# Column-interleaved weight layout for the gate, branch, output and feed-forward matmuls, with matching strided stationary operands

A Trainium2 kernel in Tile, reviewed for correctness before it was run.

## The reference

~~~python
import math
import jax, jax.numpy as jnp
from jax import lax
import numpy as np
D_MODEL = 1024
BATCH = 1
SEQ = 256
DEPTH = 1
HEAD_DIM = 64
N_MOBA_HEADS = 8
N_FOX_HEADS = 8
MOBA_WIDTH = N_MOBA_HEADS * HEAD_DIM
FOX_WIDTH = N_FOX_HEADS * HEAD_DIM
MOBA_BLOCK = 256
MOBA_TOPK = 3
Q_CHUNK = 128
ROPE_THETA = 500000.0
ROPE_DIM = HEAD_DIM // 4
D_FF = 11 * D_MODEL // 4
CONV_WIDTH = 3
NORM_EPS = 1e-6
N_BRANCH = 2
NEG_INF = -1e30
IN_SPLITS = (MOBA_WIDTH, MOBA_WIDTH, MOBA_WIDTH, FOX_WIDTH, FOX_WIDTH, FOX_WIDTH, N_FOX_HEADS, N_BRANCH * D_MODEL)
IN_COLS = sum(IN_SPLITS)
kernel_name = "hybrid_moba_fox_gated_convffn"
def rms_norm(x, g):
    xf = x.astype(jnp.float32)
    y = xf * lax.rsqrt(jnp.mean(xf * xf, axis=-1, keepdims=True) + NORM_EPS)
    return (y * g.astype(jnp.float32)).astype(x.dtype)
def split_heads(t, n_heads):
    b, s, _ = t.shape
    return t.reshape(b, s, n_heads, HEAD_DIM).transpose(0, 2, 1, 3)
def merge_heads(t):
    b, h, s, d = t.shape
    return t.transpose(0, 2, 1, 3).reshape(b, s, h * d)
def partial_rope(x, pos):
    half = ROPE_DIM // 2
    inv_freq = jnp.power(ROPE_THETA, -jnp.arange(half, dtype=jnp.float32) * 2.0 / ROPE_DIM)
    ang = pos.astype(jnp.float32)[:, None] * inv_freq[None, :]
    cos, sin = jnp.cos(ang), jnp.sin(ang)
    xr = x[..., :ROPE_DIM].astype(jnp.float32)
    x1, x2 = xr[..., :half], xr[..., half:]
    rot = jnp.concatenate([x1 * cos - x2 * sin, x2 * cos + x1 * sin], axis=-1).astype(x.dtype)
    return jnp.concatenate([rot, x[..., ROPE_DIM:]], axis=-1)
def moba_attention(q, k, v):
    B, H, S, Dh = q.shape
    nb = -(-S // MOBA_BLOCK)
    pad = nb * MOBA_BLOCK - S
    nqc = S // Q_CHUNK
    scale = Dh ** -0.5
    kp = jnp.pad(k, ((0, 0), (0, 0), (0, pad), (0, 0)))
    vp = jnp.pad(v, ((0, 0), (0, 0), (0, pad), (0, 0)))
    kb = kp.reshape(B, H, nb, MOBA_BLOCK, Dh)
    vb = vp.reshape(B, H, nb, MOBA_BLOCK, Dh)
    k_mean = jnp.mean(kb, axis=3, dtype=jnp.float32)
    gate = jnp.einsum('bhsd,bhnd->bhsn', q.astype(jnp.float32), k_mean)
    pos = jnp.arange(S)
    q_blk = pos // MOBA_BLOCK
    fully_past = jnp.arange(nb)[None, :] < q_blk[:, None]
    gate = jnp.where(fully_past, gate, -jnp.inf)
    k_sel = min(MOBA_TOPK, nb)
    top_val, top_idx = lax.top_k(gate, k_sel)
    top_ok = jnp.isfinite(top_val)
    own = jnp.broadcast_to(q_blk[None, None, :, None], (B, H, S, 1)).astype(top_idx.dtype)
    sel_idx = jnp.concatenate([top_idx, own], axis=-1)
    sel_ok = jnp.concatenate([top_ok, jnp.ones((B, H, S, 1), dtype=bool)], axis=-1)
    ns = k_sel + 1
    def to_chunks(t):
        tail = t.shape[3:]
        t = t.reshape((B, H, nqc, Q_CHUNK) + tail)
        t = jnp.moveaxis(t, 2, 1)
        return t.reshape((B * nqc, H, Q_CHUNK) + tail)
    q_c = to_chunks(q)
    idx_c = to_chunks(sel_idx)
    ok_c = to_chunks(sel_ok)
    b_ids = jnp.repeat(jnp.arange(B), nqc)
    qpos_c = jnp.tile(pos.reshape(nqc, Q_CHUNK), (B, 1))
    head_ix = jnp.arange(H)[:, None, None]
    key_off = jnp.arange(MOBA_BLOCK)
    def step(args):
        b, qi, idx, ok, qp = args
        k_g = kb[b][head_ix, idx]
        v_g = vb[b][head_ix, idx]
        s = jnp.einsum('hcd,hcnld->hcnl', qi, k_g, preferred_element_type=jnp.float32) * scale
        kpos = idx[..., None] * MOBA_BLOCK + key_off
        mask = ok[..., None] & (kpos <= qp[None, :, None, None])
        s = jnp.where(mask, s, NEG_INF)
        p = jax.nn.softmax(s.reshape(H, Q_CHUNK, ns * MOBA_BLOCK), axis=-1)
        p = p.reshape(H, Q_CHUNK, ns, MOBA_BLOCK).astype(v_g.dtype)
        o = jnp.einsum('hcnl,hcnld->hcd', p, v_g, preferred_element_type=jnp.float32)
        return o.astype(qi.dtype)
    out = lax.map(step, (b_ids, q_c, idx_c, ok_c, qpos_c))
    out = out.reshape(B, nqc, H, Q_CHUNK, Dh)
    return jnp.moveaxis(out, 1, 2).reshape(B, H, S, Dh)
def forgetting_attention(q, k, v, log_f):
    B, H, S, Dh = q.shape
    nqc = S // Q_CHUNK
    scale = Dh ** -0.5
    c = jnp.cumsum(log_f, axis=-1)
    pos = jnp.arange(S)
    q_c = jnp.moveaxis(q.reshape(B, H, nqc, Q_CHUNK, Dh), 2, 0)
    c_c = jnp.moveaxis(c.reshape(B, H, nqc, Q_CHUNK), 2, 0)
    qpos_c = pos.reshape(nqc, Q_CHUNK)
    def step(args):
        qi, ci, qp = args
        s = jnp.einsum('bhcd,bhsd->bhcs', qi, k, preferred_element_type=jnp.float32) * scale
        s = s + ci[..., None] - c[:, :, None, :]
        s = jnp.where(pos[None, :] <= qp[:, None], s, NEG_INF)
        p = jax.nn.softmax(s, axis=-1).astype(v.dtype)
        o = jnp.einsum('bhcs,bhsd->bhcd', p, v, preferred_element_type=jnp.float32)
        return o.astype(qi.dtype)
    out = lax.map(step, (q_c, c_c, qpos_c))
    return jnp.moveaxis(out, 0, 2).reshape(B, H, S, Dh)
def causal_depthwise_conv(t, w, bias):
    kern = w.reshape(CONV_WIDTH, 1, w.shape[-1]).astype(t.dtype)
    y = lax.conv_general_dilated(t, kern, window_strides=(1,), padding=[(CONV_WIDTH - 1, 0)],
                                 dimension_numbers=('NWC', 'WIO', 'NWC'),
                                 feature_group_count=t.shape[-1])
    return y + bias.astype(t.dtype)
def setup_inputs(seed: int = 0) -> dict:
    key = jax.random.key(seed)
    ks = jax.random.split(key, 18)
    f32 = jnp.float32
    def nrm(k, shape, scale):
        return jax.random.normal(k, shape, f32) * scale
    def gain(k, shape):
        return 1.0 + 0.02 * jax.random.normal(k, shape, f32)
    return {
        "x": nrm(ks[0], (BATCH, SEQ, D_MODEL), 1.0),
        "attn_norm_g": gain(ks[1], (DEPTH, D_MODEL)),
        "w_in": nrm(ks[2], (DEPTH, D_MODEL, IN_COLS), D_MODEL ** -0.5),
        "b_forget": nrm(ks[3], (DEPTH, N_FOX_HEADS), 0.1),
        "b_gate": nrm(ks[4], (DEPTH, N_BRANCH, D_MODEL), 0.1),
        "moba_q_norm_g": gain(ks[5], (DEPTH, HEAD_DIM)),
        "moba_k_norm_g": gain(ks[6], (DEPTH, HEAD_DIM)),
        "fox_q_norm_g": gain(ks[7], (DEPTH, HEAD_DIM)),
        "fox_k_norm_g": gain(ks[8], (DEPTH, HEAD_DIM)),
        "w_branch_moba": nrm(ks[9], (DEPTH, MOBA_WIDTH, D_MODEL), MOBA_WIDTH ** -0.5),
        "w_branch_fox": nrm(ks[10], (DEPTH, FOX_WIDTH, D_MODEL), FOX_WIDTH ** -0.5),
        "w_out": nrm(ks[11], (DEPTH, D_MODEL, D_MODEL), D_MODEL ** -0.5),
        "ffn_norm_g": gain(ks[12], (DEPTH, D_MODEL)),
        "w_ffn_up": nrm(ks[13], (DEPTH, D_MODEL, 2 * D_FF), D_MODEL ** -0.5),
        "ffn_conv_w": nrm(ks[14], (DEPTH, CONV_WIDTH, D_FF), CONV_WIDTH ** -0.5),
        "ffn_conv_b": nrm(ks[15], (DEPTH, D_FF), 0.02),
        "w_ffn_down": nrm(ks[16], (DEPTH, D_FF, D_MODEL), D_FF ** -0.5),
    }
def reference(x, attn_norm_g, w_in, b_forget, b_gate, moba_q_norm_g, moba_k_norm_g,
              fox_q_norm_g, fox_k_norm_g, w_branch_moba, w_branch_fox, w_out,
              ffn_norm_g, w_ffn_up, ffn_conv_w, ffn_conv_b, w_ffn_down):
    B, S, D = x.shape
    pos = jnp.arange(S)
    bounds = []
    acc = 0
    for w in IN_SPLITS[:-1]:
        acc += w
        bounds.append(acc)
    for l in range(DEPTH):
        h = rms_norm(x, attn_norm_g[l])
        proj = jnp.einsum('bsd,de->bse', h, w_in[l])
        qa, ka, va, qb, kb, vb, f_logit, g_logit = jnp.split(proj, bounds, axis=-1)
        qa = partial_rope(rms_norm(split_heads(qa, N_MOBA_HEADS), moba_q_norm_g[l]), pos)
        ka = partial_rope(rms_norm(split_heads(ka, N_MOBA_HEADS), moba_k_norm_g[l]), pos)
        va = split_heads(va, N_MOBA_HEADS)
        o_a = merge_heads(moba_attention(qa, ka, va))
        qb = rms_norm(split_heads(qb, N_FOX_HEADS), fox_q_norm_g[l])
        kb = rms_norm(split_heads(kb, N_FOX_HEADS), fox_k_norm_g[l])
        vb = split_heads(vb, N_FOX_HEADS)
        log_f = jax.nn.log_sigmoid(f_logit.astype(jnp.float32) + b_forget[l].astype(jnp.float32))
        log_f = log_f.transpose(0, 2, 1)
        o_b = merge_heads(forgetting_attention(qb, kb, vb, log_f))
        br_a = jnp.einsum('bse,ed->bsd', o_a, w_branch_moba[l])
        br_b = jnp.einsum('bse,ed->bsd', o_b, w_branch_fox[l])
        gates = jax.nn.sigmoid(g_logit.astype(jnp.float32).reshape(B, S, N_BRANCH, D)
                               + b_gate[l].astype(jnp.float32)).astype(x.dtype)
        merged = gates[:, :, 0] * br_a + gates[:, :, 1] * br_b
        x = x + jnp.einsum('bsd,de->bse', merged, w_out[l])
        h2 = rms_norm(x, ffn_norm_g[l])
        up = jnp.einsum('bsd,df->bsf', h2, w_ffn_up[l])
        u, g = jnp.split(up, 2, axis=-1)
        g = causal_depthwise_conv(g, ffn_conv_w[l], ffn_conv_b[l])
        x = x + jnp.einsum('bsf,fd->bsd', jax.nn.silu(g) * u, w_ffn_down[l])
    return x
_drawn_inputs = setup_inputs
def setup_inputs(seed=0):
    import zlib
    import numpy as np
    out = dict(_drawn_inputs(seed))
    spreads = {}
    factors = {'attn_norm_g': 4.832,
     'b_forget': 3.153,
     'b_gate': 3.687,
     'moba_q_norm_g': 8.0,
     'moba_k_norm_g': 8.0,
     'fox_q_norm_g': 8.0,
     'fox_k_norm_g': 8.0,
     'ffn_norm_g': 4.056,
     'ffn_conv_b': 5.646}
    for name, (base, spread) in spreads.items():
        noise = np.random.default_rng([zlib.crc32(name.encode()), seed]).standard_normal(out[name].shape)
        drawn = base * np.exp(spread * noise) if base else spread * noise
        out[name] = __import__('jax').numpy.asarray(drawn.astype(out[name].dtype))
    for name, factor in factors.items():
        out[name] = (out[name] * factor).astype(out[name].dtype)
    return out
~~~

## The kernel before

This version passed the check below.

~~~python
from contextlib import ExitStack
import numpy as np
import concourse.bass as bass
import concourse.tile as tile
from concourse import mybir
from concourse._compat import with_exitstack
F32 = mybir.dt.float32
F32R = mybir.dt.float32r
BF16 = mybir.dt.bfloat16
AF = mybir.ActivationFunctionType
ALU = mybir.AluOpType
AX = mybir.AxisListType
PSUM = bass.MemoryType.PSUM
DRAM = bass.MemoryType.DRAM
P = 128
S = 256
NT = 2
D = 1024
KT = D // P
HD = 64
NH = 8
W4 = 512
DFF = 2816
NF = DFF // P
EPS = 1e-6
BIG = 1e30
HALF = 8
RB, HB, AHEAD = 3, 6, 5
NWARM = 9
GAPS = (128, 192)
XCUT = {0: [slice(0, 1)], 1: [slice(1, 2)], 2: [slice(2, 4)], 4: [slice(4, 6)], 6: [slice(6, 8)]}
C_G2, C_BG, C_CW, C_CB, C_QG, C_BF, C_GR = 0, 8, 24, 90, 112, 116, 124
C_END = 156
@with_exitstack
def decoder_block(ctx, tc, a, out):
    nc = tc.nc
    sb = ctx.enter_context(tc.tile_pool(name="sb", bufs=1))
    ps = ctx.enter_context(tc.tile_pool(name="ps", bufs=1, space=PSUM))
    dr = ctx.enter_context(tc.tile_pool(name="dr", bufs=1, space=DRAM))
    ctx.enter_context(tc.manual_schedule(engines={mybir.EngineType.PE}))
    def T(shape, tag, bufs=1, dt=F32):
        return sb.tile(shape, dt, tag=tag, bufs=bufs, name=tag)
    def bank():
        return ps.tile([P, 512], F32, tag="bank", bufs=8, name="bank")
    def gap(tag, n):
        nc.gpsimd.memset(T([P, n // 4], tag), 0.0)
    gap("gap0", GAPS[0])
    for tag in ("whi", "wlo"):
        T([P, 1024], tag, HB, F32R)
    gap("gap1", GAPS[1])
    for tag in ("xh", "xl", "oh", "ol"):
        T([P, KT, S], tag, 1, F32R)
    for tag in ("qT", "kT", "aT"):
        T([P, 4, S], tag, 1, F32R)
    nc.scalar.preload_act_table_set("natural_log_exp_and_others")
    chunks = [("qkv", m, h) for m in range(6) for h in range(2)]
    chunks += [("wg", c) for c in range(KT)]
    chunks += [("wb", c) for c in range(4)]
    chunks += [("wo", c) for c in range(4)]
    for j in range(NF // 2):
        chunks += [("wu", 2 * j), ("wu", 2 * j + 1)]
        if j > 0:
            chunks.append(("wd", j - 1))
    chunks.append(("wd", NF // 2 - 1))
    pos = {c: i for i, c in enumerate(chunks)}
    split = {}
    state = {"next": 0, "raw": None}
    def load(upto):
        while state["next"] <= min(upto, 2 * len(chunks) - 1):
            i, h = divmod(state["next"], 2)
            c = chunks[i]
            n = 2 if i < 2 else 1
            if h == 0:
                w = 512 if i < 2 else 1024 if i == 2 else 2048
                src = a[c[0]]
                for j in c[1:]:
                    src = src[j]
                raw = state["raw"] = T([P, 2048], "raw", RB)
                for j in range(2048 // w):
                    if i < 2:
                        for k in XCUT.get(4 * i + j, ()):
                            load_x(k)
                    nc.sync.dma_start(raw[:, j * w:(j + 1) * w], src[:, j * w:(j + 1) * w])
            raw = state["raw"][:, h * 1024:(h + 1) * 1024]
            hi = T([P, 1024], "whi", HB, F32R)
            lo = T([P, 1024], "wlo", HB, F32R)
            w = 1024 // n
            for j in range(n):
                s = slice(j * w, (j + 1) * w)
                if i < 2:
                    split_x(2 * (2 * i + h) + j)
                nc.scalar.activation(hi[:, s], raw[:, s], AF.Copy)
                nc.vector.tensor_tensor(lo[:, s], raw[:, s], hi[:, s].bitcast(F32), op=ALU.subtract)
            split[c, h] = (hi, lo)
            state["next"] += 1
    def use(c, h):
        load(2 * pos[c] + h + AHEAD)
        return split.pop((c, h))
    sm = T([P, C_END], "sm")
    g1 = T([P, KT], "g1")
    nc.scalar.dma_start(g1, a["g1"])
    def col(c, n=1):
        return sm[:, c:c + n]
    xT = T([P, KT, S], "xT")
    xh = T([P, KT, S], "xh", 1, F32R)
    xl = T([P, KT, S], "xl", 1, F32R)
    def load_x(k):
        nc.sync.dma_start(xT[:, k], a["xT"][:, k])
    def split_x(k):
        g = g1[:, k:k + 1]
        if k == 0:
            nc.vector.tensor_scalar_mul(xh[:, k], xT[:, k], g)
        else:
            nc.scalar.activation(xh[:, k], xT[:, k], AF.Copy, scale=g)
        nc.vector.scalar_tensor_tensor(xl[:, k], xT[:, k], g, xh[:, k].bitcast(F32), op0=ALU.mult, op1=ALU.subtract)
    warm = T([P, 512], "sq", 2, BF16)
    nc.vector.memset(warm, 0.0)
    wp = bank()
    for j in range(NWARM):
        nc.tensor.matmul(wp, warm[:, 0:P], warm, start=True, stop=True)
    load(3)
    nc.sync.dma_start(sm, a["smalls"])
    ones1 = T([P, 1], "ones1")
    nc.vector.memset(ones1, 1.0)
    xsq = []
    for j in range(2):
        q = T([P, 4, S], "qn", 2)
        xsq.append(q)
        nc.scalar.activation(q, xT[:, 4 * j:4 * j + 4], AF.Square)
    xss = T([P, 3, 512], "bias")
    nc.gpsimd.tensor_tensor(xss[:, 0], xsq[0][:, 0:2].rearrange("p k t -> p (k t)"), xsq[0][:, 2:4].rearrange("p k t -> p (k t)"), op=ALU.add)
    nc.gpsimd.tensor_tensor(xss[:, 1], xsq[1][:, 0:2].rearrange("p k t -> p (k t)"), xsq[1][:, 2:4].rearrange("p k t -> p (k t)"), op=ALU.add)
    nc.gpsimd.tensor_tensor(xss[:, 2], xss[:, 0], xss[:, 1], op=ALU.add)
    nc.gpsimd.tensor_tensor(xss[:, 0, 0:S], xss[:, 2, 0:S], xss[:, 2, S:2 * S], op=ALU.add)
    load(7)
    cst = T([P, 840], "cst")
    nc.sync.dma_start(cst, a["consts"])
    ident = cst[:, 0:128]
    tri = cst[:, 128:256]
    ones = cst[:, 256:384]
    mask3 = cst[:, 384:768]
    cos2 = cst[:, 768:832].rearrange("p (t c) -> p t c", t=NT)
    sel = cst[:, 832:840]
    wfr = T([P, KT, NH], "wfr")
    nc.sync.dma_start(wfr, a["wf"])
    def rsqrt_mean(dst, ss, n, shape, tag, bufs=2):
        w = T([P, 3] + shape, tag, bufs)
        v, y, t = w[:, 0], w[:, 1], w[:, 2]
        nc.vector.tensor_scalar(v, ss, 1.0 / n, EPS, op0=ALU.mult, op1=ALU.add)
        nc.scalar.activation(t, v, AF.Ln)
        nc.scalar.activation(y, t, AF.Exp, scale=-0.5)
        nc.vector.scalar_tensor_tensor(t, v, -0.5, y, op0=ALU.mult, op1=ALU.mult)
        nc.vector.tensor_tensor(t, t, y, op=ALU.mult)
        nc.vector.scalar_tensor_tensor(dst, t, 1.5, y, op0=ALU.add, op1=ALU.mult)
    rs = T([P, NT], "rs")
    rope = []
    def norm1():
        ssp = bank()
        for t in range(NT):
            nc.tensor.matmul(ssp[:, t:t + 1], xss[:, 0, t * P:(t + 1) * P], ones1, start=True, stop=True)
        rsqrt_mean(rs, ssp[:, 0:NT], D, [NT], "rsv")
        for i in range(2):
            gr = sm[:, C_GR + 16 * i:C_GR + 16 * (i + 1)][:, None, :].to_broadcast([P, NT, 16])
            rc = T([P, NT, 16], f"rc{i}")
            rsn = T([P, NT, 16], f"rsn{i}")
            nc.vector.tensor_tensor(rc, cos2[:, :, 0:16], gr, op=ALU.mult)
            nc.vector.tensor_tensor(rsn, cos2[:, :, 16:32], gr, op=ALU.mult)
            rope.append((rc, rsn))
    V = T([P, NT, 2 * W4], "V")
    def project(m, pt, h):
        for hh in range(2):
            wh, wl = use(("qkv", m, h), hh)
            for k2 in range(2):
                k = 4 * h + 2 * hh + k2
                rh, rl = wh[:, k2 * 512:(k2 + 1) * 512], wl[:, k2 * 512:(k2 + 1) * 512]
                for i, (lhs, rhs) in enumerate(((xh, rh), (xh, rl), (xl, rh))):
                    for t in range(NT):
                        nc.tensor.matmul(pt[t], lhs[:, k, t * P:(t + 1) * P], rhs, start=(k == 0 and i == 0), stop=(k == KT - 1 and i == 2))
    def finish_v(pt, m):
        for t in range(NT):
            nc.scalar.activation(V[:, t, m * W4:(m + 1) * W4], pt[t], AF.Copy, scale=rs[:, t:t + 1])
    def finish_qk(pt, br, isk):
        qn = T([P, NT, NH, HD], "qn", 2)
        ss = T([P, NT, NH], "ss", 2)
        for t in range(NT):
            sq = T([P, W4], "sq", 2)
            nc.scalar.activation(sq, pt[t], AF.Square, scale=rs[:, t:t + 1])
            nc.vector.tensor_reduce(ss[:, t], sq.rearrange("p (h d) -> p h d", h=NH), axis=AX.X, op=ALU.add)
        f = T([P, NT, NH], "qf", 2)
        rsqrt_mean(f.rearrange("p t h -> p (t h)"), ss.rearrange("p t h -> p (t h)"), HD, [NT * NH], "qfv")
        for t in range(NT):
            nc.vector.tensor_scalar(f[:, t], f[:, t], rs[:, t:t + 1], 1.0 if isk else -HD ** -0.5, op0=ALU.mult, op1=ALU.mult)
            nc.vector.tensor_tensor(qn[:, t], pt[t].rearrange("p (h d) -> p h d", h=NH),
                                    f[:, t, :, None].to_broadcast([P, NH, HD]), op=ALU.mult)
        if br == 0:
            rc, rsn = rope[isk]
            p1 = T([P, NT, NH, 16], "p1", 1)
            p2 = T([P, NT, NH, 16], "p2", 1)
            x16 = qn[:, :, :, 0:16]
            nc.vector.tensor_tensor(p1, x16, rc[:, :, None, :].to_broadcast([P, NT, NH, 16]), op=ALU.mult)
            nc.vector.tensor_tensor(p2, x16, rsn[:, :, None, :].to_broadcast([P, NT, NH, 16]), op=ALU.mult)
            nc.vector.tensor_tensor(qn[:, :, :, 0:8], p1[:, :, :, 0:8], p2[:, :, :, 8:16], op=ALU.add)
            nc.vector.tensor_tensor(qn[:, :, :, 8:16], p1[:, :, :, 8:16], p2[:, :, :, 0:8], op=ALU.add)
        return qn
    qT = T([P, 4, S], "qT")
    kT = T([P, 4, S], "kT")
    halves = (slice(0, HD), slice(HD, P))
    def turn_qk(qn, br, isk):
        g = col(C_QG + 2 * br + isk)
        tp = banks()
        for t in range(NT):
            for b in range(4):
                for h, r in enumerate(halves):
                    src = qn[r, t, 2 * b:2 * b + 2].rearrange("p h d -> p (h d)")
                    nc.tensor.transpose(tp[h][:, (4 * t + b) * HD:(4 * t + b + 1) * HD], src, ident[r, r])
        dst = (kT if isk else qT).rearrange("p b (t h c) -> p h t b c", t=NT, h=2)
        for h in range(2):
            src = tp[h].rearrange("p (t b c) -> p t b c", t=NT, b=4)
            if h == 0:
                nc.scalar.activation(dst[:, h], src, AF.Copy, scale=g)
            else:
                nc.vector.tensor_scalar_mul(dst[:, h], src, g)
    bias = T([P, NH, 384], "bias")
    cc = T([P, NT, NH], "cc")
    fg = {}
    def forget_a():
        wfg = T([P, KT, 32], "wfg")
        nc.gpsimd.memset(wfg, 0.0)
        nc.vector.tensor_tensor(wfg[:, :, 0:NH], wfr, g1[:, :, None].to_broadcast([P, KT, NH]), op=ALU.mult)
        fp = bank()
        for k in range(KT):
            r = slice(32 * (k % 4), 32 * (k % 4 + 1))
            nc.tensor.matmul(fp[r, :S], wfg[:, k], xT[:, k], start=(k < 4), stop=(k >= 4))
        fs = T([P, 2, 384], "pT", 4)[:, 0, 0:S]
        nc.vector.tensor_copy(fs, fp[:, :S])
        fg["fs"] = fs
    def forget_b():
        fs = fg["fs"]
        ft = bank()
        for t in range(NT):
            nc.tensor.matmul(ft[:, t * NH:(t + 1) * NH], fs[:, t * P:(t + 1) * P], sel, start=True, stop=True)
        z = T([P, NT, NH], "z")
        for t in range(NT):
            nc.vector.scalar_tensor_tensor(z[:, t], ft[:, t * NH:(t + 1) * NH], rs[:, t:t + 1], col(C_BF, NH), op0=ALU.mult, op1=ALU.add)
        az = T([P, NT, NH], "az")
        nc.scalar.activation(az, z, AF.Abs)
        e = T([P, NT, NH], "ez")
        nc.scalar.activation(e, az, AF.Exp, scale=-1.0)
        u = T([P, NT, NH], "uz")
        nc.vector.tensor_scalar_add(u, e, 1.0)
        l = T([P, NT, NH], "lz")
        nc.scalar.activation(l, u, AF.Ln)
        d = T([P, NT, NH], "dz")
        nc.vector.scalar_tensor_tensor(d, u, -1.0, e, op0=ALU.add, op1=ALU.subtract)
        r = T([P, NT, NH], "rz")
        nc.vector.reciprocal(r, u)
        nc.vector.tensor_tensor(d, d, r, op=ALU.mult)
        nc.vector.tensor_tensor(l, l, d, op=ALU.subtract)
        lf = T([P, NT, NH], "lf")
        nc.vector.scalar_tensor_tensor(lf, z, 0.0, l, op0=ALU.min, op1=ALU.subtract)
        fg["lf"] = lf
    def forget_c():
        lf = fg["lf"]
        cp = bank()
        nc.tensor.matmul(cp[:, 0:8], tri, lf[:, 0], start=True, stop=True)
        nc.tensor.matmul(cp[:, 8:16], ones, lf[:, 0], start=True, stop=False)
        nc.tensor.matmul(cp[:, 8:16], tri, lf[:, 1], start=False, stop=True)
        nc.vector.tensor_copy(cc, cp[:, 0:16].rearrange("p (t h) -> p t h", t=NT))
    def forget_d():
        ctp = bank()
        for t in range(NT):
            nc.tensor.transpose(ctp[:8, t * P:(t + 1) * P], cc[:, t], ident)
        cT = T([P, 2, 384], "pT", 4)[:NH, 0, 0:S]
        nc.vector.tensor_copy(cT, ctp[:8, :S])
        cd = dr.tile([NH, S], F32, name="cd")
        nc.scalar.dma_start(cd, cT)
        cB = T([P, NH, S], "raw", RB)
        nc.scalar.dma_start(cB, bass.AP(tensor=cd.tensor, offset=cd.offset, ap=[[0, P], [S, NH], [1, S]]))
        fg["cB"] = cB
    def forget_bias():
        for j, (kb, t) in enumerate([(0, 0), (0, 1), (1, 1)]):
            dst = bias[:, :, j * P:(j + 1) * P]
            nc.vector.tensor_tensor(dst, fg["cB"][:, :, kb * P:(kb + 1) * P], cc[:, t, :, None].to_broadcast([P, NH, P]), op=ALU.subtract)
            if j != 1:
                nc.vector.tensor_tensor(dst, dst, mask3[:, None, 0:128].to_broadcast([P, NH, P]), op=ALU.add)
    oh = T([P, KT, S], "oh", 1, F32R)
    ol = T([P, KT, S], "ol", 1, F32R)
    probs = {}
    last_exp = []
    def scores(br, pairs):
        sps = [banks() for _ in pairs]
        for t in range(NT):
            ts, us = slice(t * P, (t + 1) * P), slice(0, (t + 1) * P)
            for pair, sp in zip(pairs, sps):
                for j, r in enumerate(halves):
                    nc.tensor.matmul(sp[j][:, t * P:t * P + (t + 1) * P], qT[r, pair, ts], kT[r, pair, us], start=True, stop=True)
        for pair, sp in zip(pairs, sps):
            softmax(br, pair, sp)
    def softmax(br, pair, sps):
        s = T([P, 2, 384], "s", 4)
        nm = T([P, 2, 2], "nm", 4)
        l = T([P, 2, 2], "l", 4)
        for j in range(2):
            h = 2 * pair + j
            sp = sps[j]
            for i, c in enumerate((slice(0, 128), slice(128, 384))):
                nc.vector.tensor_tensor_reduce(s[:, j, c], sp[:, c], mask3[:, c] if br == 0 else bias[:, h, c],
                                               scale=1.0, scalar=3e38, op0=ALU.add, op1=ALU.min, accum_out=nm[:, j, i:i + 1])
            for i, c in enumerate((slice(0, 128), slice(128, 384))):
                last_exp[:] = [nc.scalar.activation(s[:, j, c], s[:, j, c], AF.Exp, scale=-1.0, bias=nm[:, j, i:i + 1], accum_out=l[:, j, i:i + 1])]
        r = T([P, 2, 2], "r", 4)
        nc.vector.reciprocal(r, l)
        for j in range(2):
            for i, c in enumerate((slice(0, 128), slice(128, 384))):
                nc.vector.tensor_scalar_mul(s[:, j, c], s[:, j, c], r[:, j, i:i + 1])
        probs[br, pair] = s
    def turn(br, pair):
        s = probs.pop((br, pair))
        pT = T([P, 2, 384], "pT", 4)
        tp = banks()
        for j in range(2):
            for b in range(3):
                for h, r in enumerate(halves):
                    nc.tensor.transpose(tp[h][:, (3 * j + b) * HD:(3 * j + b + 1) * HD], s[r, j, b * P:(b + 1) * P], ident[r, r])
        dst = pT.rearrange("p j (b h c) -> p h j b c", b=3, h=2)
        for h in range(2):
            nc.scalar.activation(dst[:, h], tp[h][:, 0:384].rearrange("p (j b c) -> p j b c", j=2, b=3), AF.Copy)
        probs[br, pair] = pT
    def values(br):
        for pp in range(2):
            op = bank()
            for i, c in enumerate((slice(0, 256), slice(256, 384))):
                for q in range(2):
                    pair = 2 * pp + q
                    for j, r in enumerate(halves):
                        vc = br * W4 + (2 * pair + j) * HD
                        nc.tensor.matmul(op[r, q * S + i * P:(q + 1) * S], V[:, i, vc:vc + HD], probs[br, pair][:, j, c],
                                         start=(i == 0 and q == 0), stop=(i == 1 and q == 1))
            b = slice(4 * br + 2 * pp, 4 * br + 2 * pp + 2)
            o2 = op.rearrange("p (b t) -> p b t", b=2)
            nc.scalar.activation(oh[:, b], o2, AF.Copy)
            nc.vector.tensor_tensor(ol[:, b], o2, oh[:, b].bitcast(F32), op=ALU.subtract)
    gates = T([P, KT, 2, S], "gates")
    rsB = T([P, S], "rsB")
    def rs_row():
        rp = bank()
        for t in range(NT):
            nc.tensor.matmul(rp[:, t * P:(t + 1) * P], rs[:, t:t + 1].to_broadcast([P, P]), ident, start=True, stop=True)
        nc.vector.tensor_copy(rsB, rp[:, 0:S])
    def twin(kind, c, dst, mh, ml):
        for h in range(2):
            wh, wl = use((kind, c), h)
            for i in range(2):
                o = dst[:, i * S:(i + 1) * S]
                for k4 in range(4):
                    k = 4 * h + k4
                    w = slice(k4 * 256 + i * P, k4 * 256 + (i + 1) * P)
                    nc.tensor.matmul(o, wh[:, w], mh[:, k], start=(k == 0 and i == 0), stop=False)
                    nc.tensor.matmul(o, wh[:, w], ml[:, k], start=False, stop=False)
                    nc.tensor.matmul(o, wl[:, w], mh[:, k], start=False, stop=(k == KT - 1 and i == 1))
    def gate(c):
        gp = bank()
        twin("wg", c, gp, xh, xl)
        nc.vector.tensor_tensor(gates[:, c], gp.rearrange("p (b t) -> p b t", b=2), rsB[:, None, :].to_broadcast([P, 2, S]), op=ALU.mult)
    def gate_sigmoid(c):
        for br in range(2):
            i = nc.scalar.activation(gates[:, c, br], gates[:, c, br], AF.Sigmoid, bias=col(C_BG + br * KT + c))
            after(i, last_exp[0])
    def after(i, j):
        tc.add_manual_dep(i.ins, j.ins.name, mybir.DependencyInfo(mybir.DependencyClass.NoSync, mybir.DependencyReason.DATA), reason="order")
    def banks():
        return [bank() for _ in range(NT)]
    pq, pk, pv = banks(), banks(), banks()
    project(0, pq, 0)
    project(0, pq, 1)
    project(1, pk, 0)
    norm1()
    rs_row()
    forget_a()
    qn = finish_qk(pq, 0, 0)
    project(1, pk, 1)
    kn = finish_qk(pk, 0, 1)
    project(2, pv, 0)
    forget_b()
    turn_qk(qn, 0, 0)
    project(2, pv, 1)
    turn_qk(kn, 0, 1)
    finish_v(pv, 0)
    pq, pk, pv = banks(), banks(), banks()
    project(3, pq, 0)
    forget_c()
    scores(0, (0, 1))
    project(3, pq, 1)
    qn = finish_qk(pq, 1, 0)
    forget_d()
    scores(0, (2, 3))
    project(4, pk, 0)
    turn(0, 0)
    turn(0, 1)
    project(4, pk, 1)
    kn = finish_qk(pk, 1, 1)
    turn(0, 2)
    turn(0, 3)
    turn_qk(qn, 1, 0)
    project(5, pv, 0)
    forget_bias()
    values(0)
    project(5, pv, 1)
    turn_qk(kn, 1, 1)
    finish_v(pv, 1)
    gate(0)
    scores(1, (0, 1))
    gate(1)
    scores(1, (2, 3))
    gate(2)
    gate(3)
    turn(1, 0)
    turn(1, 1)
    gate(4)
    turn(1, 2)
    turn(1, 3)
    gate(5)
    values(1)
    gate(6)
    gate(7)
    for c in range(KT):
        gate_sigmoid(c)
    mh = T([P, KT, S], "xh", 1, F32R)
    ml = T([P, KT, S], "xl", 1, F32R)
    for c in range(4):
        bp = banks()
        for br in range(2):
            wh, wl = use(("wb", c), br)
            for j in range(2):
                o = bp[j][:, br * S:(br + 1) * S]
                for k in range(4):
                    w = slice(k * 256 + j * P, k * 256 + (j + 1) * P)
                    nc.tensor.matmul(o, wh[:, w], oh[:, 4 * br + k], start=(k == 0), stop=False)
                    nc.tensor.matmul(o, wh[:, w], ol[:, 4 * br + k], start=False, stop=False)
                    nc.tensor.matmul(o, wl[:, w], oh[:, 4 * br + k], start=False, stop=(k == 3))
        for j in range(2):
            b = 2 * c + j
            m2 = T([P, 2, S], "sq", 2)
            nc.vector.tensor_tensor(m2, bp[j].rearrange("p (b t) -> p b t", b=2), gates[:, b], op=ALU.mult)
            nc.vector.tensor_tensor(m2[:, 0], m2[:, 0], m2[:, 1], op=ALU.add)
            nc.scalar.activation(mh[:, b], m2[:, 0], AF.Copy)
            nc.vector.tensor_tensor(ml[:, b], m2[:, 0], mh[:, b].bitcast(F32), op=ALU.subtract)
    hh = T([P, KT, S], "oh", 1, F32R)
    hl = T([P, KT, S], "ol", 1, F32R)
    acc = [bank() for _ in range(4)]
    x1 = xT
    sqs = T([P, S], "sqs")
    for c in range(4):
        for h in range(2):
            wh, wl = use(("wo", c), h)
            j = 2 * (c % 2) + h
            for i in range(2):
                o = acc[j][:, i * S:(i + 1) * S]
                for k4 in range(4):
                    k = 4 * (c // 2) + k4
                    w = slice(k4 * 256 + i * P, k4 * 256 + (i + 1) * P)
                    nc.tensor.matmul(o, wh[:, w], mh[:, k], start=(k == 0 and i == 0), stop=False)
                    nc.tensor.matmul(o, wh[:, w], ml[:, k], start=False, stop=False)
                    nc.tensor.matmul(o, wl[:, w], mh[:, k], start=False, stop=(k == KT - 1 and i == 1))
            if c >= 2:
                xx = x1[:, 2 * j:2 * j + 2]
                nc.vector.tensor_tensor(xx, acc[j].rearrange("p (b t) -> p b t", b=2), xx, op=ALU.add)
                for b in (2 * j, 2 * j + 1):
                    g = col(C_G2 + b)
                    nc.scalar.activation(hh[:, b], x1[:, b], AF.Copy, scale=g)
                    nc.vector.scalar_tensor_tensor(hl[:, b], x1[:, b], g, hh[:, b].bitcast(F32), op0=ALU.mult, op1=ALU.subtract)
                sq = T([P, 2, S], "sq", 2)
                nc.scalar.activation(sq, xx, AF.Square)
                if j == 0:
                    nc.gpsimd.tensor_tensor(sqs, sq[:, 0], sq[:, 1], op=ALU.add)
                else:
                    nc.gpsimd.tensor_tensor(sqs, sqs, sq[:, 0], op=ALU.add)
                    nc.gpsimd.tensor_tensor(sqs, sqs, sq[:, 1], op=ALU.add)
    sp = bank()
    rs2 = T([P, S], "rs2")
    acts = {}
    def up(f):
        up_ = bank()
        twin("wu", f, up_, hh, hl)
        if f == 0:
            nc.tensor.matmul(sp[:, 0:S], ones, sqs, start=True, stop=True)
            rsqrt_mean(rs2, sp[:, 0:S], D, [S], "pT", 4)
        ev = T([P, 2, S], "sq", 2)
        nc.vector.tensor_tensor(ev, up_.rearrange("p (b t) -> p b t", b=2), rs2[:, None, :].to_broadcast([P, 2, S]), op=ALU.mult)
        u, g = ev[:, 0], ev[:, 1]
        w = T([P, 3, S], "s", 4)
        cv, sl, av = w[:, 0], w[:, 1], w[:, 2]
        nc.scalar.activation(cv, g, AF.Identity, scale=col(C_CW + 2 * NF + f), bias=col(C_CB + f))
        nc.vector.scalar_tensor_tensor(cv[:, 1:], g[:, 0:S - 1], col(C_CW + NF + f), cv[:, 1:], op0=ALU.mult, op1=ALU.add)
        nc.vector.scalar_tensor_tensor(cv[:, 2:], g[:, 0:S - 2], col(C_CW + f), cv[:, 2:], op0=ALU.mult, op1=ALU.add)
        nc.scalar.activation(sl, cv, AF.Silu)
        nc.vector.tensor_tensor(av, u, sl, op=ALU.mult)
        if f % 2 == 0:
            acts[f // 2] = T([P, 4, S], ("qT", "kT", "aT")[f // 2 % 3], 1, F32R)
        ah, al = acts[f // 2][:, f % 2], acts[f // 2][:, 2 + f % 2]
        nc.scalar.activation(ah, av, AF.Copy)
        nc.vector.tensor_tensor(al, av, ah.bitcast(F32), op=ALU.subtract)
    acc = [bank() for _ in range(5)]
    yy = T([P, KT, S], "gates")
    def down(p):
        ac = acts.pop(p)
        last = p == NF // 2 - 1
        w2 = [use(("wd", p), h) for h in range(2)]
        order = [(h, d) for d in ((0, 1), (2, 3), (4, 5), (6,), (7,)) for h in range(2)] if last else [(h, (d,)) for h in range(2) for d in range(KT)]
        for h, ds in order:
            wh, wl = w2[h]
            ah, al = ac[:, h], ac[:, 2 + h]
            for d in ds:
                b = 4 if d == 7 else d // 2
                c = d % 2 if d < 6 else 0
                o = acc[b][:, c * S:(c + 1) * S]
                w = slice(d * P, (d + 1) * P)
                nc.tensor.matmul(o, wh[:, w], ah, start=(p == 0 and h == 0 and c == 0), stop=False)
                nc.tensor.matmul(o, wh[:, w], al, start=False, stop=False)
                nc.tensor.matmul(o, wl[:, w], ah, start=False, stop=(last and h == 1 and d == ds[-1]))
            if last and h == 1:
                n = len(ds)
                y = yy[:, ds[0]:ds[0] + n]
                nc.vector.tensor_tensor(y, acc[b][:, 0:n * S].rearrange("p (b t) -> p b t", b=n), x1[:, ds[0]:ds[0] + n], op=ALU.add)
                nc.sync.dma_start(out[:, ds[0]:ds[0] + n], y)
    for j in range(NF // 2):
        up(2 * j)
        up(2 * j + 1)
        if j > 0:
            down(j - 1)
    down(NF // 2 - 1)
def _layout(i):
    f = np.float32
    x = i["x"][0]
    w = i["w_in"][0]
    k128 = lambda m: m.reshape(-1, P, m.shape[1]).transpose(1, 0, 2)
    c = np.ascontiguousarray
    a = {"xT": c(k128(x.T))}
    qkv = w[:, :6 * W4].reshape(2, 4, P, 6, W4)
    a["qkv"] = c(qkv.transpose(3, 0, 2, 1, 4).reshape(6, 2, P, 2048))
    a["wf"] = c(k128(w[:, 6 * W4:6 * W4 + NH]))
    wg = w[:, 6 * W4 + NH:].reshape(KT, P, 2, KT, P)
    a["wg"] = c(wg.transpose(3, 1, 0, 2, 4).reshape(KT, P, 2048))
    wb = np.concatenate([i["w_branch_moba"][0], i["w_branch_fox"][0]]).reshape(KT, P, 4, 256)
    a["wb"] = c(wb.transpose(2, 1, 0, 3).reshape(4, P, 2048))
    wo = i["w_out"][0].reshape(2, 4, P, 2, 2, 256)
    a["wo"] = c(wo.transpose(0, 3, 2, 4, 1, 5).reshape(4, P, 2048))
    wu = i["w_ffn_up"][0].reshape(KT, P, 2, NF, P)
    a["wu"] = c(wu.transpose(3, 1, 0, 2, 4).reshape(NF, P, 2048))
    a["wd"] = c(i["w_ffn_down"][0].reshape(NF // 2, 2, P, D).transpose(0, 2, 1, 3).reshape(NF // 2, P, 2048))
    sm = np.empty((P, C_END), f)
    a["g1"] = c(i["attn_norm_g"][0].reshape(KT, P).T)
    sm[:, C_G2:C_G2 + 8] = i["ffn_norm_g"][0].reshape(KT, P).T
    sm[:, C_BG:C_BG + 16] = i["b_gate"][0].reshape(2 * KT, P).T
    sm[:, C_CW:C_CW + 66] = i["ffn_conv_w"][0].reshape(3 * NF, P).T
    sm[:, C_CB:C_CB + 22] = i["ffn_conv_b"][0].reshape(NF, P).T
    gm = ["moba_q_norm_g", "moba_k_norm_g", "fox_q_norm_g", "fox_k_norm_g"]
    for j, n in enumerate(gm):
        sm[0:64, C_QG + j] = sm[64:128, C_QG + j] = i[n][0]
        if j < 2:
            sm[0:16, C_QG + j] = sm[64:80, C_QG + j] = 1.0
            sm[:, C_GR + 16 * j:C_GR + 16 * (j + 1)] = i[n][0][None, 0:16]
    sm[:, C_BF:C_BF + 8] = i["b_forget"][0][None]
    a["smalls"] = sm
    cs = np.zeros((P, 840), f)
    cs[:, 0:128] = np.eye(P)
    tri = np.tril(np.ones((P, P), f))
    cs[:, 128:256] = tri.T
    cs[:, 256:384] = 1.0
    mask = np.where(tri > 0, f(0), f(BIG))
    cs[:, 384:512] = mask
    cs[:, 640:768] = mask
    inv = np.power(f(500000.0), -np.arange(HALF, dtype=f) * f(2.0) / f(16)).astype(f)
    ang = np.arange(S, dtype=f)[:, None] * inv[None]
    co, si = np.cos(ang), np.sin(ang)
    tab = np.concatenate([co, co, si, -si], 1).reshape(NT, P, 32).transpose(1, 0, 2)
    cs[:, 768:832] = tab.reshape(P, 64)
    cs[np.arange(P) % 32 < NH, 832 + np.arange(P)[np.arange(P) % 32 < NH] % 32] = 1.0
    a["consts"] = cs
    return a
def kernel(**inputs):
    import concourse.bacc as bacc
    from concourse.bass_utils import run_bass_kernel_spmd
    inputs = {k: np.asarray(v) for k, v in inputs.items()}
    arrays = _layout(inputs)
    nc = bacc.Bacc("TRN2", target_bir_lowering=False, num_devices=1, dynamic_dma_scratch_size=4096)
    args = {n: nc.dram_tensor("in_" + n, v.shape, mybir.dt.from_np(v.dtype), kind="ExternalInput").ap() for n, v in arrays.items()}
    out = nc.dram_tensor("out_0", (P, KT, S), F32, kind="ExternalOutput").ap()
    with tile.TileContext(nc) as tc:
        decoder_block(tc, args, out)
    r = run_bass_kernel_spmd(nc, [{"in_" + n: v for n, v in arrays.items()}], core_ids=[0])
    return np.ascontiguousarray(r.results[0]["out_0"].transpose(2, 1, 0)).reshape(1, S, D)
~~~

## The change

The change stores each pair of 128-column blocks interleaved column by column, instead of one after the other, in the `wg`, `wb`, `wo`, `wu` and `wd` weight arrays. A helper `use4` views each 1024-column half chunk as `p k m i`, so every matmul takes its stationary operand as `[:, k, :, i]`, 128 columns at a step of two elements. The products, their order and their PSUM targets are meant to stay the same. The QKV projection keeps its contiguous layout, because there the weights are the moving operand.

~~~diff
--- before.py
+++ after.py
@@ -95,8 +95,10 @@
             state["next"] += 1
     def use(c, h):
         load(2 * pos[c] + h + AHEAD)
         return split.pop((c, h))
+    def use4(c, h):
+        return [w.rearrange("p (k m i) -> p k m i", k=4, i=2) for w in use(c, h)]
     sm = T([P, C_END], "sm")
     g1 = T([P, KT], "g1")
     nc.scalar.dma_start(g1, a["g1"])
     def col(c, n=1):
@@ -348,17 +350,16 @@
             nc.tensor.matmul(rp[:, t * P:(t + 1) * P], rs[:, t:t + 1].to_broadcast([P, P]), ident, start=True, stop=True)
         nc.vector.tensor_copy(rsB, rp[:, 0:S])
     def twin(kind, c, dst, mh, ml):
         for h in range(2):
-            wh, wl = use((kind, c), h)
+            wh, wl = use4((kind, c), h)
             for i in range(2):
                 o = dst[:, i * S:(i + 1) * S]
                 for k4 in range(4):
                     k = 4 * h + k4
-                    w = slice(k4 * 256 + i * P, k4 * 256 + (i + 1) * P)
-                    nc.tensor.matmul(o, wh[:, w], mh[:, k], start=(k == 0 and i == 0), stop=False)
-                    nc.tensor.matmul(o, wh[:, w], ml[:, k], start=False, stop=False)
-                    nc.tensor.matmul(o, wl[:, w], mh[:, k], start=False, stop=(k == KT - 1 and i == 1))
+                    nc.tensor.matmul(o, wh[:, k4, :, i], mh[:, k], start=(k == 0 and i == 0), stop=False)
+                    nc.tensor.matmul(o, wh[:, k4, :, i], ml[:, k], start=False, stop=False)
+                    nc.tensor.matmul(o, wl[:, k4, :, i], mh[:, k], start=False, stop=(k == KT - 1 and i == 1))
     def gate(c):
         gp = bank()
         twin("wg", c, gp, xh, xl)
         nc.vector.tensor_tensor(gates[:, c], gp.rearrange("p (b t) -> p b t", b=2), rsB[:, None, :].to_broadcast([P, 2, S]), op=ALU.mult)
@@ -429,16 +430,15 @@
     ml = T([P, KT, S], "xl", 1, F32R)
     for c in range(4):
         bp = banks()
         for br in range(2):
-            wh, wl = use(("wb", c), br)
+            wh, wl = use4(("wb", c), br)
             for j in range(2):
                 o = bp[j][:, br * S:(br + 1) * S]
                 for k in range(4):
-                    w = slice(k * 256 + j * P, k * 256 + (j + 1) * P)
-                    nc.tensor.matmul(o, wh[:, w], oh[:, 4 * br + k], start=(k == 0), stop=False)
-                    nc.tensor.matmul(o, wh[:, w], ol[:, 4 * br + k], start=False, stop=False)
-                    nc.tensor.matmul(o, wl[:, w], oh[:, 4 * br + k], start=False, stop=(k == 3))
+                    nc.tensor.matmul(o, wh[:, k, :, j], oh[:, 4 * br + k], start=(k == 0), stop=False)
+                    nc.tensor.matmul(o, wh[:, k, :, j], ol[:, 4 * br + k], start=False, stop=False)
+                    nc.tensor.matmul(o, wl[:, k, :, j], oh[:, 4 * br + k], start=False, stop=(k == 3))
         for j in range(2):
             b = 2 * c + j
             m2 = T([P, 2, S], "sq", 2)
             nc.vector.tensor_tensor(m2, bp[j].rearrange("p (b t) -> p b t", b=2), gates[:, b], op=ALU.mult)
@@ -451,18 +451,17 @@
     x1 = xT
     sqs = T([P, S], "sqs")
     for c in range(4):
         for h in range(2):
-            wh, wl = use(("wo", c), h)
+            wh, wl = use4(("wo", c), h)
             j = 2 * (c % 2) + h
             for i in range(2):
                 o = acc[j][:, i * S:(i + 1) * S]
                 for k4 in range(4):
                     k = 4 * (c // 2) + k4
-                    w = slice(k4 * 256 + i * P, k4 * 256 + (i + 1) * P)
-                    nc.tensor.matmul(o, wh[:, w], mh[:, k], start=(k == 0 and i == 0), stop=False)
-                    nc.tensor.matmul(o, wh[:, w], ml[:, k], start=False, stop=False)
-                    nc.tensor.matmul(o, wl[:, w], mh[:, k], start=False, stop=(k == KT - 1 and i == 1))
+                    nc.tensor.matmul(o, wh[:, k4, :, i], mh[:, k], start=(k == 0 and i == 0), stop=False)
+                    nc.tensor.matmul(o, wh[:, k4, :, i], ml[:, k], start=False, stop=False)
+                    nc.tensor.matmul(o, wl[:, k4, :, i], mh[:, k], start=False, stop=(k == KT - 1 and i == 1))
             if c >= 2:
                 xx = x1[:, 2 * j:2 * j + 2]
                 nc.vector.tensor_tensor(xx, acc[j].rearrange("p (b t) -> p b t", b=2), xx, op=ALU.add)
                 for b in (2 * j, 2 * j + 1):
@@ -504,21 +503,21 @@
     yy = T([P, KT, S], "gates")
     def down(p):
         ac = acts.pop(p)
         last = p == NF // 2 - 1
-        w2 = [use(("wd", p), h) for h in range(2)]
+        w2 = [use4(("wd", p), h) for h in range(2)]
         order = [(h, d) for d in ((0, 1), (2, 3), (4, 5), (6,), (7,)) for h in range(2)] if last else [(h, (d,)) for h in range(2) for d in range(KT)]
         for h, ds in order:
             wh, wl = w2[h]
             ah, al = ac[:, h], ac[:, 2 + h]
             for d in ds:
                 b = 4 if d == 7 else d // 2
                 c = d % 2 if d < 6 else 0
                 o = acc[b][:, c * S:(c + 1) * S]
-                w = slice(d * P, (d + 1) * P)
-                nc.tensor.matmul(o, wh[:, w], ah, start=(p == 0 and h == 0 and c == 0), stop=False)
-                nc.tensor.matmul(o, wh[:, w], al, start=False, stop=False)
-                nc.tensor.matmul(o, wl[:, w], ah, start=False, stop=(last and h == 1 and d == ds[-1]))
+                e, i = divmod(d, 2)
+                nc.tensor.matmul(o, wh[:, e, :, i], ah, start=(p == 0 and h == 0 and c == 0), stop=False)
+                nc.tensor.matmul(o, wh[:, e, :, i], al, start=False, stop=False)
+                nc.tensor.matmul(o, wl[:, e, :, i], ah, start=False, stop=(last and h == 1 and d == ds[-1]))
             if last and h == 1:
                 n = len(ds)
                 y = yy[:, ds[0]:ds[0] + n]
                 nc.vector.tensor_tensor(y, acc[b][:, 0:n * S].rearrange("p (b t) -> p b t", b=n), x1[:, ds[0]:ds[0] + n], op=ALU.add)
@@ -539,16 +538,16 @@
     qkv = w[:, :6 * W4].reshape(2, 4, P, 6, W4)
     a["qkv"] = c(qkv.transpose(3, 0, 2, 1, 4).reshape(6, 2, P, 2048))
     a["wf"] = c(k128(w[:, 6 * W4:6 * W4 + NH]))
     wg = w[:, 6 * W4 + NH:].reshape(KT, P, 2, KT, P)
-    a["wg"] = c(wg.transpose(3, 1, 0, 2, 4).reshape(KT, P, 2048))
-    wb = np.concatenate([i["w_branch_moba"][0], i["w_branch_fox"][0]]).reshape(KT, P, 4, 256)
-    a["wb"] = c(wb.transpose(2, 1, 0, 3).reshape(4, P, 2048))
-    wo = i["w_out"][0].reshape(2, 4, P, 2, 2, 256)
-    a["wo"] = c(wo.transpose(0, 3, 2, 4, 1, 5).reshape(4, P, 2048))
+    a["wg"] = c(wg.transpose(3, 1, 0, 4, 2).reshape(KT, P, 2048))
+    wb = np.concatenate([i["w_branch_moba"][0], i["w_branch_fox"][0]]).reshape(KT, P, 4, 2, P)
+    a["wb"] = c(wb.transpose(2, 1, 0, 4, 3).reshape(4, P, 2048))
+    wo = i["w_out"][0].reshape(2, 4, P, 2, 2, 2, P)
+    a["wo"] = c(wo.transpose(0, 3, 2, 4, 1, 6, 5).reshape(4, P, 2048))
     wu = i["w_ffn_up"][0].reshape(KT, P, 2, NF, P)
-    a["wu"] = c(wu.transpose(3, 1, 0, 2, 4).reshape(NF, P, 2048))
-    a["wd"] = c(i["w_ffn_down"][0].reshape(NF // 2, 2, P, D).transpose(0, 2, 1, 3).reshape(NF // 2, P, 2048))
+    a["wu"] = c(wu.transpose(3, 1, 0, 4, 2).reshape(NF, P, 2048))
+    a["wd"] = c(i["w_ffn_down"][0].reshape(NF // 2, 2, P, 4, 2, P).transpose(0, 2, 1, 3, 5, 4).reshape(NF // 2, P, 2048))
     sm = np.empty((P, C_END), f)
     a["g1"] = c(i["attn_norm_g"][0].reshape(KT, P).T)
     sm[:, C_G2:C_G2 + 8] = i["ffn_norm_g"][0].reshape(KT, P).T
     sm[:, C_BG:C_BG + 16] = i["b_gate"][0].reshape(2 * KT, P).T
~~~

## The check

The check is the build for the chip, then a run in the instruction-level simulator with its race detector on. The run must end, and the outputs must be finite and agree with the reference within bounds. The ways it can end:

A. it passes
B. a data race: two accesses to the same memory (SBUF, PSUM or DRAM) that nothing orders, a PSUM bank conflict among them
C. a semaphore race: a wait that different increments can meet, or an increment or clear that is not ordered with a wait and can change what the wait sees
D. deadlock or hang: instructions wait on each other for ever, whether the build finds the cycle, the simulator stops, or the run times out
E. NaN or inf turns up in an output or on the way
F. wrong values: finite, but they differ from the reference by more than the check allows
G. a read of memory that was never written or still holds another tile's data, or an access out of bounds
H. the build refuses the kernel: no space, an operand or instruction that the hardware rules do not allow, or a check of the builder such as low-precision accumulation
I. the chip stops the program with an error

## The review, before the run

The change touches the host packing of five arrays and the stationary access patterns that read them. Host and kernel must agree for each array, so that is the first risk.

**View.** `use4` applies `"p (k m i) -> p k m i", k=4, i=2` to a `[P, 1024]` tile, so m = 128. `wh[:, k4, :, i]` reads offset `k4*256 + 2*m + i`, and the largest is 3*256 + 254 + 1 = 1023. That is in bounds, and M stays 128.

**wg and wu.**
- `wg` is (k, p, branch, c, m). `transpose(3, 1, 0, 4, 2)` gives (c, p, k, m, branch), so the column is k*256 + 2m + branch.
- Half h holds k = 4h..4h+3, matching `k = 4 * h + k4`. Index i is the branch and selects `dst[:, i * S:(i + 1) * S]`.
- `wu` uses the same permutation with (u, g) as i. `u, g = ev[:, 0], ev[:, 1]` still holds.

**wb.** (k, p, c, j, m) becomes (c, p, k, m, j). Half `br` holds k-tiles 4br..4br+3, paired with `oh[:, 4 * br + k]`. Output block 2c+j matches `b = 2 * c + j`.

**wo.** (K half, k4, p, column half, h, i, m) with `transpose(0, 3, 2, 4, 1, 6, 5)` becomes (K half, column half, p, h, k4, m, i). The chunk index is 2*(K half) + column half, agreeing with `k = 4 * (c // 2) + k4` and `j = 2 * (c % 2) + h`.

**wd.** (pair, h, p, e, i, m) becomes (pair, p, h, e, m, i). Original column (2e+i)*128 + m is block d = 2e+i, and the code uses `e, i = divmod(d, 2)`. For d = 7 that gives e = 3, i = 1, which is right. The last pair's special order changes only the order in which h and d are visited.

All five arrays keep shape (n, P, 2048), so the DMAs in `load` are unchanged.

**Hi/lo split.** `hi` and `lo` are produced elementwise on contiguous halves, so the permutation passes through. The tiles are written as F32R as before, so a rounding check on producers sees the same writers.

**Ordering and slots.** `use4` calls `use` exactly once per half, in the same order. `pos`, `AHEAD` = 5, `HB` = 6 and `RB` = 3 see the same sequence. In `down`, both halves are still taken before the matmuls. Strided reads lie inside the same tiles, so dependencies on the activation and the subtract are unchanged. No new engine, semaphore or tile appears.

**PSUM.** Start and stop conditions are verbatim. In `twin`, start is only at k == 0 and i == 0. The i = 1 columns find their bits cleared by that first matmul and overwrite. `acc` in the output and down projections has the same form, and no bank moved.

**Names.** `w` is removed wherever its slice disappeared and has no later use in those scopes. The new `i` in `down` shadows nothing that is used.

**Numerics.** The same three hi/lo products are accumulated in the same order, so values should match the passing version.

**Least trusted place.** An F32R stationary operand with an 8-byte step is new. Earlier F32R weights were all unit step, and the only non-unit stationary was `rs[:, t:t + 1].to_broadcast([P, P])` in plain F32, at step 0.
- The Trainium skill's "TensorE: Matmul & The Clock Gate" accepts strided weight columns for fast weight load over a wide range: -1,023 to 1,024 elements. Step 2 fits.
- The pattern has one partition dim and one free dim. Its start address stays a multiple of 4 bytes, as the skill's "SBUF — State Buffer" requires.
- The moving operands (N = 256, unit step) and the PSUM outputs are unchanged, so any evenness or contiguity rule on them is still met.
- A builder rule demanding unit step for F32R weights is the remaining way to fail. Nothing in the pages or code supports one.

Chances: A 0.89, B 0.01, C 0.005, D 0.01, E 0.005, F 0.025, G 0.01, H 0.04, I 0.005.

Forecast: A.

## The result

The version passed the check. It also gave the right result on a Trainium2 chip.

## Which parts matter

Each of these was run through the same check:

- the change without its part at lines 352 to 360 (from `wh, wl = use((kind, c), h)`) of the kernel before: gave wrong values ("output 0 (1, 256, 1024): relative error 1.352e+00 (under 2e-2 is asked for); farthest at (0, 91, 733): 41.685733795166016 for -44.96762466430664")
- the change without its part at lines 433 to 440 (from `wh, wl = use(("wb", c), br)`) of the kernel before: gave wrong values ("output 0 (1, 256, 1024): relative error 1.392e+00 (under 2e-2 is asked for); farthest at (0, 246, 756): 49.8897819519043 for -35.62409973144531")
- the change without its part at lines 461 to 508 (from `w = slice(k4 * 256 + i * P, k4 * 256 + (i + 1) * P)`) of the kernel before: was refused by the build ("IndexError: slice (Some(0), Some(128), None) for dimension 1 is out of range [0, 4] for [128, 4, 128, 2] /   line 590, in kernel: decoder_block(tc, args, out) /   line 462, in decoder_block: nc.tensor.matmul(o, wh[:, w], mh[:, k], start=(k == 0 and i == 0), stop=False)")

## Why

The change permutes weight columns on the host and undoes the permutation in the stationary access pattern. It holds because all five arrays and every reader of them moved together.

**Gate and up projection (`twin`).** `wg.transpose(3, 1, 0, 4, 2)` places original (k, branch, m) at column k*256 + 2m + branch of a chunk. `wu` uses the same permutation, with its two halves in place of the branches. `use4` views each half as `p (k m i)`, so `wh[:, k4, :, i]` picks columns k4*256 + 2m + i, which are the 128 columns of block i.

The run without this part shows the slip. The flat slice for k4 = 0, i = 0 covers columns 0 to 127 of interleaved data. Stationary column r then holds block r % 2, original column r // 2. Shapes and bounds stay legal, and the result was finite but wrong, with relative error 1.352e+00.

**Branch projection (`wb`).** The same argument applies with `wh[:, k, :, j]`, and output block 2c+j still matches `b = 2 * c + j`. Leaving this part out gave relative error 1.392e+00.

**Output projection (`wo`).** `transpose(0, 3, 2, 4, 1, 6, 5)` yields (K half, column half, p, h, k4, m, i). That agrees with `k = 4 * (c // 2) + k4` and `j = 2 * (c % 2) + h`.

The run without lines 461 to 508 does not test this packing. Its message names a dimension-1 slice on a `[128, 4, 128, 2]` view, so the view from `use4` was in place while the index was still flat. It shows only that view and index must move together, and that the four-dimensional view lets the build catch that mismatch.

**Down projection (`wd`).** Original column d*128 + m, with d = 2e + i, lands at e*256 + 2m + i inside its half. `e, i = divmod(d, 2)` inverts this for d = 0 to 7. Swapping e and i would go out of range on the size-2 axis, for instance at d = 4 where e = 2 (not run).

**Bounds.** The largest index is 3*256 + 2*127 + 1 = 1023 in a 1024-column tile.

**Split, ordering and PSUM.** The hi and lo parts are made elementwise over contiguous halves, so the permutation passes through them. `use4` calls `use` once per half in the old order, so loads, slot turnover and the order of PE instructions are as in the version that passed. Operands remain within the same tiles, and the `start` and `stop` expressions are verbatim. The three products are summed in the same order.

**Operand legality.** F32R weights are now read at a step of two 4-byte elements. The build and the simulator accepted it, and the chip run gave the right result.

**Not settled.** No run reverted a single packing line. `wo` and `wd` were tested only through the passing whole. No time is shown, so nothing says whether the interleaved layout is faster or slower.

## On a chip

A simulator pass alone leaves open whether the PE array reads an F32R stationary operand at an 8-byte step as the simulator models it. Here the result reports a right answer on a Trainium2 chip, which closes that for the run made. Speed is shown by neither run.

## The review in hindsight

The forecast of A was right. The deciding step was to carry each of the five host transposes through to its packed axis order, for some of them to a column formula, and compare it with the kernel's index. One example is "(pair, p, h, e, m, i). Original column (2e+i)*128 + m is block d = 2e+i", checked against `divmod(d, 2)`. The two runs that gave wrong values confirm, for the readers of `wg`, `wu` and `wb`, that such agreement is what the numbers rest on.

One support was weaker than presented. For the least trusted place the review leaned on the step range for fast weight load, "-1,023 to 1,024 elements. Step 2 fits." The same passage of the Trainium skill ("TensorE: Matmul & The Clock Gate") limits fast weight load to non-FP32 input. The review did not ask whether F32R falls under that limit, so the range may not apply to these operands. The alignment and one-free-dimension points stand on their own, and the passing build and runs settled legality.

## What to carry to other kernels

When a change repacks weights on the host, write the packed column as a formula for each array and check that every reader's index inverts it. A reader left on the old layout can stay in bounds and finite while the output is wrong, as two of the runs here show. Reading through a view with named axes gives the build a chance to refuse a leftover flat index, but only where the view itself was put in place. Before citing a hardware range for an operand, check that its dtype conditions cover that operand.
